# Engine placement of the weight splits and of the last tile's second modulation, and the scheduling of the expert input transposes in the MoE loop

A Trainium2 kernel in Tile, reviewed for correctness before it was run.

## The reference

~~~python
import math
import jax
import jax.numpy as jnp
from jax import lax
import numpy as np
D_MODEL = 1024
BATCH = 1
SEQ = 1024
DEPTH = 1
D_MIX = D_MODEL
HGRN_WIDTH = D_MIX // 2
RET_WIDTH = D_MIX - HGRN_WIDTH
HGRN_HEADS = 4
HGRN_DK = HGRN_WIDTH // HGRN_HEADS
HGRN_DV = HGRN_WIDTH // HGRN_HEADS
RET_HEADS = 4
RET_DK = RET_WIDTH // RET_HEADS
RET_DV = RET_WIDTH // RET_HEADS
CHUNK = 64
ROPE_BASE = 10000.0
PROJ_SIZES = (HGRN_HEADS * HGRN_DK, HGRN_HEADS * HGRN_DK, HGRN_HEADS * HGRN_DV, HGRN_HEADS * HGRN_DV,
              RET_HEADS * RET_DK, RET_HEADS * RET_DK, RET_HEADS * RET_DV, RET_HEADS * RET_DV)
D_PROJ = sum(PROJ_SIZES)
N_GROUPS = 4
EXPERTS_PER_GROUP = 8
N_EXPERTS = N_GROUPS * EXPERTS_PER_GROUP
TOP_K = 2
D_EXPERT = D_MODEL // 2
MOE_BLOCK = 128
DEEPNORM_ALPHA = (2.0 * DEPTH) ** 0.25
DEEPNORM_BETA = (8.0 * DEPTH) ** -0.25
LN_EPS = 1e-5
kernel_name = "hymba_style_hgrn2_retention_hmoe_deepnorm_adaln"
def _layer_norm(x, w=None, b=None):
    xf = x.astype(jnp.float32)
    mu = jnp.mean(xf, axis=-1, keepdims=True)
    var = jnp.mean(jnp.square(xf - mu), axis=-1, keepdims=True)
    y = (xf - mu) * lax.rsqrt(var + LN_EPS)
    if w is not None:
        y = y * w.astype(jnp.float32) + b.astype(jnp.float32)
    return y.astype(x.dtype)
def _head_rms_norm(o, w):
    H, d = o.shape[2], o.shape[3]
    o = o * lax.rsqrt(jnp.mean(jnp.square(o), axis=-1, keepdims=True) + LN_EPS)
    return o * w.astype(jnp.float32).reshape(H, d)
def _head_group_norm(o, w):
    H, d = o.shape[2], o.shape[3]
    mu = jnp.mean(o, axis=-1, keepdims=True)
    var = jnp.mean(jnp.square(o - mu), axis=-1, keepdims=True)
    return (o - mu) * lax.rsqrt(var + LN_EPS) * w.astype(jnp.float32).reshape(H, d)
def _to_chunks(t):
    B, S, H, d = t.shape
    return t.reshape(B, S // CHUNK, CHUNK, H, d).transpose(0, 3, 1, 2, 4)
def _from_chunks(t):
    B, H, N, C, d = t.shape
    return t.transpose(0, 2, 3, 1, 4).reshape(B, N * C, H, d)
def _chunk_state_scan(decay, kv):
    B, H, N, dk, dv = kv.shape
    def step(state, inp):
        d_n, kv_n = inp
        return d_n[..., None] * state + kv_n, state
    s0 = jnp.zeros((B, H, dk, dv), kv.dtype)
    _, s_before = lax.scan(step, s0, (jnp.moveaxis(decay, 2, 0), jnp.moveaxis(kv, 2, 0)))
    return jnp.moveaxis(s_before, 0, 2)
def _hgrn2_chunkwise(q, log_f, k, v):
    C = q.shape[3]
    causal = jnp.tril(jnp.ones((C, C), dtype=bool))
    b = jnp.cumsum(log_f, axis=3)
    q_in = q * jnp.exp(b)
    k_in = k * jnp.exp(-b)
    a = jnp.where(causal, jnp.einsum('bhntd,bhnsd->bhnts', q_in, k_in), 0.0)
    o_intra = jnp.einsum('bhnts,bhnsv->bhntv', a, v)
    b_last = b[:, :, :, -1:, :]
    kv = jnp.einsum('bhnsd,bhnsv->bhndv', k * jnp.exp(b_last - b), v)
    s_before = _chunk_state_scan(jnp.exp(b_last[:, :, :, 0, :]), kv)
    return o_intra + jnp.einsum('bhntd,bhndv->bhntv', q_in, s_before)
def _retention_chunkwise(q, k, v, log_gamma):
    C = q.shape[3]
    idx = jnp.arange(C, dtype=jnp.float32)
    rel = idx[:, None] - idx[None, :]
    causal = rel >= 0
    dmat = jnp.where(causal, jnp.exp(jnp.where(causal, rel, 0.0)[None] * log_gamma[:, None, None]), 0.0)
    scores = jnp.einsum('bhntd,bhnsd->bhnts', q, k) * dmat[None, :, None]
    o_intra = jnp.einsum('bhnts,bhnsv->bhntv', scores, v)
    k_decay = jnp.exp((C - 1.0 - idx)[None, :] * log_gamma[:, None])
    kv = jnp.einsum('bhnsd,bhnsv->bhndv', k * k_decay[None, :, None, :, None], v)
    B, H, N = q.shape[0], q.shape[1], q.shape[2]
    chunk_decay = jnp.broadcast_to(jnp.exp(C * log_gamma)[None, :, None, None], (B, H, N, 1))
    s_before = _chunk_state_scan(chunk_decay, kv)
    q_decay = jnp.exp((idx + 1.0)[None, :] * log_gamma[:, None])
    o_inter = jnp.einsum('bhntd,bhndv->bhntv', q, s_before) * q_decay[None, :, None, :, None]
    return o_intra + o_inter
def _rotary(t, cos, sin):
    half = t.shape[-1] // 2
    t1, t2 = t[..., :half], t[..., half:]
    return jnp.concatenate([t1 * cos - t2 * sin, t1 * sin + t2 * cos], axis=-1)
def _hybrid_mixer(h, positions, w_in, w_out, lb, hgrn_norm_w, ret_norm_w):
    B, S, _ = h.shape
    proj = jnp.einsum('bsd,de->bse', h, w_in).astype(jnp.float32)
    offs = np.cumsum(PROJ_SIZES)[:-1].tolist()
    hq, hf, hi, hg, rq, rk, rv, rg = jnp.split(proj, offs, axis=-1)
    lbh = lb.astype(jnp.float32).reshape(HGRN_HEADS, HGRN_DK)
    z = hf.reshape(B, S, HGRN_HEADS, HGRN_DK)
    log_f = jnp.log(lbh + (1.0 - lbh) * jax.nn.sigmoid(z))
    k_a = (1.0 - lbh) * jax.nn.sigmoid(-z)
    q_a = jax.nn.silu(hq.reshape(B, S, HGRN_HEADS, HGRN_DK))
    v_a = hi.reshape(B, S, HGRN_HEADS, HGRN_DV)
    o_a = _from_chunks(_hgrn2_chunkwise(_to_chunks(q_a), _to_chunks(log_f), _to_chunks(k_a), _to_chunks(v_a)))
    o_a = _head_rms_norm(o_a, hgrn_norm_w) * jax.nn.silu(hg.reshape(B, S, HGRN_HEADS, HGRN_DV))
    inv_freq = jnp.power(ROPE_BASE, -jnp.arange(0, RET_DK, 2, dtype=jnp.float32) / RET_DK)
    ang = positions.astype(jnp.float32)[..., None] * inv_freq
    cos = jnp.cos(ang)[:, :, None, :]
    sin = jnp.sin(ang)[:, :, None, :]
    q_b = _rotary(rq.reshape(B, S, RET_HEADS, RET_DK), cos, sin) * (RET_DK ** -0.5)
    k_b = _rotary(rk.reshape(B, S, RET_HEADS, RET_DK), cos, sin)
    v_b = rv.reshape(B, S, RET_HEADS, RET_DV)
    log_gamma = jnp.log(1.0 - jnp.exp2(-5.0 - jnp.arange(RET_HEADS, dtype=jnp.float32)))
    o_b = _from_chunks(_retention_chunkwise(_to_chunks(q_b), _to_chunks(k_b), _to_chunks(v_b), log_gamma))
    o_b = _head_group_norm(o_b, ret_norm_w) * jax.nn.silu(rg.reshape(B, S, RET_HEADS, RET_DV))
    o = jnp.concatenate([o_a.reshape(B, S, -1), o_b.reshape(B, S, -1)], axis=-1).astype(h.dtype)
    return jnp.einsum('bse,ed->bsd', o, w_out)
def _grouped_experts(x, expert_idx, gates, w_gate, w_up, w_down):
    N, D = x.shape
    K = expert_idx.shape[1]
    E = w_gate.shape[0]
    flat_e = expert_idx.reshape(-1)
    flat_tok = jnp.repeat(jnp.arange(N, dtype=jnp.int32), K)
    flat_g = gates.reshape(-1)
    order = jnp.argsort(flat_e)
    se, stok, sg = flat_e[order], flat_tok[order], flat_g[order]
    counts = jnp.bincount(flat_e, length=E).astype(jnp.int32)
    starts = jnp.cumsum(counts) - counts
    padded = ((counts + MOE_BLOCK - 1) // MOE_BLOCK) * MOE_BLOCK
    pends = jnp.cumsum(padded)
    pstarts = pends - padded
    dest = pstarts[se] + (jnp.arange(N * K, dtype=jnp.int32) - starts[se])
    n_slots = ((N * K + MOE_BLOCK - 1) // MOE_BLOCK) * MOE_BLOCK + E * MOE_BLOCK
    slot_tok = jnp.full((n_slots,), N, dtype=jnp.int32).at[dest].set(stok)
    slot_g = jnp.zeros((n_slots,), x.dtype).at[dest].set(sg)
    n_blocks = n_slots // MOE_BLOCK
    block_start = jnp.arange(n_blocks, dtype=jnp.int32) * MOE_BLOCK
    block_e = jnp.minimum(jnp.searchsorted(pends, block_start, side='right'), E - 1).astype(jnp.int32)
    x_pad = jnp.concatenate([x, jnp.zeros((1, D), x.dtype)], axis=0)
    xb = x_pad[slot_tok].reshape(n_blocks, MOE_BLOCK, D)
    def expert_block(args):
        xblk, e = args
        a = xblk @ w_gate[e]
        u = xblk @ w_up[e]
        return (jax.nn.silu(a) * u) @ w_down[e]
    yb = lax.map(expert_block, (xb, block_e)).reshape(n_slots, D)
    out = jnp.zeros((N + 1, D), x.dtype).at[slot_tok].add(yb * slot_g[:, None])
    return out[:N]
def _hierarchical_moe(h, w_rg, b_rg, w_re, b_re, w_gate, w_up, w_down):
    B, S, D = h.shape
    x = h.reshape(B * S, D)
    g_logits = (x @ w_rg).astype(jnp.float32) + b_rg.astype(jnp.float32)
    g_prob = jax.nn.softmax(g_logits, axis=-1)
    g_star = jnp.argmax(g_logits, axis=-1).astype(jnp.int32)
    p_star = jnp.take_along_axis(g_prob, g_star[:, None], axis=1)
    e_logits = ((x @ w_re).astype(jnp.float32) + b_re.astype(jnp.float32)).reshape(-1, N_GROUPS, EXPERTS_PER_GROUP)
    e_sel = jnp.take_along_axis(e_logits, g_star[:, None, None], axis=1)[:, 0]
    top_v, top_i = lax.top_k(e_sel, TOP_K)
    gates = (p_star * jax.nn.softmax(top_v, axis=-1)).astype(h.dtype)
    expert_idx = (g_star[:, None] * EXPERTS_PER_GROUP + top_i).astype(jnp.int32)
    y = _grouped_experts(x, expert_idx, gates, w_gate, w_up, w_down)
    return y.reshape(B, S, D)
def setup_inputs(seed: int = 0) -> dict:
    key = jax.random.key(seed)
    ks = jax.random.split(key, 24)
    f32 = jnp.float32
    def nrm(k, shape, s):
        return s * jax.random.normal(k, shape, f32)
    beta = DEEPNORM_BETA
    col_scale = jnp.concatenate([
        jnp.full((PROJ_SIZES[0],), 1.0, f32), jnp.full((PROJ_SIZES[1],), 1.0, f32),
        jnp.full((PROJ_SIZES[2],), beta, f32), jnp.full((PROJ_SIZES[3],), 1.0, f32),
        jnp.full((PROJ_SIZES[4],), 1.0, f32), jnp.full((PROJ_SIZES[5],), 1.0, f32),
        jnp.full((PROJ_SIZES[6],), beta, f32), jnp.full((PROJ_SIZES[7],), 1.0, f32)])
    return {
        "x": jax.random.normal(ks[0], (BATCH, SEQ, D_MODEL), f32),
        "c": jax.random.normal(ks[1], (BATCH, D_MODEL), f32),
        "positions": jnp.tile(jnp.arange(SEQ, dtype=jnp.int32)[None, :], (BATCH, 1)),
        "w_ada": nrm(ks[2], (DEPTH, D_MODEL, 6 * D_MODEL), 0.5 * D_MODEL ** -0.5),
        "b_ada": nrm(ks[3], (DEPTH, 6 * D_MODEL), 0.01),
        "w_in": nrm(ks[4], (DEPTH, D_MODEL, D_PROJ), D_MODEL ** -0.5) * col_scale,
        "w_out": nrm(ks[5], (DEPTH, D_MIX, D_MODEL), D_MIX ** -0.5) * beta,
        "hgrn_lb": nrm(ks[6], (DEPTH + 1, HGRN_HEADS * HGRN_DK), 0.1),
        "hgrn_norm_w": 1.0 + nrm(ks[7], (DEPTH, HGRN_HEADS * HGRN_DV), 0.02),
        "ret_norm_w": 1.0 + nrm(ks[8], (DEPTH, RET_HEADS * RET_DV), 0.02),
        "post_ln1_w": 1.0 + nrm(ks[9], (DEPTH, D_MODEL), 0.02),
        "post_ln1_b": nrm(ks[10], (DEPTH, D_MODEL), 0.02),
        "w_rg": nrm(ks[11], (DEPTH, D_MODEL, N_GROUPS), D_MODEL ** -0.5),
        "b_rg": nrm(ks[12], (DEPTH, N_GROUPS), 0.01),
        "w_re": nrm(ks[13], (DEPTH, D_MODEL, N_EXPERTS), D_MODEL ** -0.5),
        "b_re": nrm(ks[14], (DEPTH, N_EXPERTS), 0.01),
        "w_gate": nrm(ks[15], (DEPTH, N_EXPERTS, D_MODEL, D_EXPERT), D_MODEL ** -0.5),
        "w_up": nrm(ks[16], (DEPTH, N_EXPERTS, D_MODEL, D_EXPERT), D_MODEL ** -0.5) * beta,
        "w_down": nrm(ks[17], (DEPTH, N_EXPERTS, D_EXPERT, D_MODEL), D_EXPERT ** -0.5) * beta,
        "post_ln2_w": 1.0 + nrm(ks[18], (DEPTH, D_MODEL), 0.02),
        "post_ln2_b": nrm(ks[19], (DEPTH, D_MODEL), 0.02),
    }
def reference(x, c, positions, w_ada, b_ada, w_in, w_out, hgrn_lb, hgrn_norm_w, ret_norm_w,
              post_ln1_w, post_ln1_b, w_rg, b_rg, w_re, b_re, w_gate, w_up, w_down,
              post_ln2_w, post_ln2_b):
    lb_all = jnp.cumsum(jax.nn.softmax(hgrn_lb.astype(jnp.float32), axis=0), axis=0)
    c_act = jax.nn.silu(c)
    for l in range(DEPTH):
        mod = c_act @ w_ada[l] + b_ada[l]
        shift1, scale1, gate1, shift2, scale2, gate2 = jnp.split(mod, 6, axis=-1)
        h = _layer_norm(x) * (1.0 + scale1[:, None, :]) + shift1[:, None, :]
        y = _hybrid_mixer(h, positions, w_in[l], w_out[l], lb_all[l], hgrn_norm_w[l], ret_norm_w[l])
        x = _layer_norm(DEEPNORM_ALPHA * x + gate1[:, None, :] * y, post_ln1_w[l], post_ln1_b[l])
        h = _layer_norm(x) * (1.0 + scale2[:, None, :]) + shift2[:, None, :]
        y = _hierarchical_moe(h, w_rg[l], b_rg[l], w_re[l], b_re[l], w_gate[l], w_up[l], w_down[l])
        x = _layer_norm(DEEPNORM_ALPHA * x + gate2[:, None, :] * y, post_ln2_w[l], post_ln2_b[l])
    return x
_drawn_inputs = setup_inputs
def setup_inputs(seed=0):
    import zlib
    import numpy as np
    out = dict(_drawn_inputs(seed))
    spreads = {}
    factors = {'b_ada': 8.0,
     'hgrn_lb': 8.0,
     'hgrn_norm_w': 51.068,
     'ret_norm_w': 52.517,
     'post_ln1_w': 8.06,
     'post_ln1_b': 8.195,
     'b_rg': 64.0,
     'b_re': 64.0,
     'post_ln2_w': 8.554,
     'post_ln2_b': 8.264,
     'w_rg': 6.894,
     'w_re': 6.822,
     'w_gate': 6.395,
     'w_up': 5.958,
     'w_down': 5.943}
    for name, (base, spread) in spreads.items():
        noise = np.random.default_rng([zlib.crc32(name.encode()), seed]).standard_normal(out[name].shape)
        drawn = base * np.exp(spread * noise) if base else spread * noise
        out[name] = jnp.asarray(drawn.astype(out[name].dtype))
    for name, factor in factors.items():
        out[name] = (out[name] * factor).astype(out[name].dtype)
    return out
~~~

## The kernel before

This version passed the check below.

Parts that the change does not touch are left out, as marked.

~~~python
import math
from contextlib import ExitStack
from itertools import zip_longest
import concourse.bass as bass
import concourse.tile as tile
from concourse import mybir
from concourse._compat import with_exitstack
from concourse.masks import make_identity
FT = mybir.dt.float32
FR = mybir.dt.float32r
BF = mybir.dt.bfloat16
I32 = mybir.dt.int32
AF = mybir.ActivationFunctionType
OP = mybir.AluOpType
AX = mybir.AxisListType
LNEXP = "natural_log_exp_and_others"
NSTAT = 3
ROOM = ((1, (128, 128)), (2, (128, 64)), (5, (128,)), (6, (96,)), (7, (64,)), (8, (48,)))
DFIRST, DSTEP = 5, 6
AHEAD = 3
LOADS = ((24, 14), (10 ** 6, 11))
U0 = 9
NPE = 6
# ... lines 24 to 30 left out
):
    nc = tc.nc
    T = x.shape[1]
    D = x.shape[2]
    NT = T // 128
    KT = D // 128
    NE = w_gate.shape[1]
    NG = 4
    EPG = NE // NG
    ALPHA = 2.0 ** 0.25
    EPS = 1e-5
    C = 128
    DK = 128
    lgam = [math.log(1.0 - 2.0 ** (-5.0 - h)) for h in range(4)]
    consts = ctx.enter_context(tc.tile_pool(name="consts", bufs=1))
    dram = ctx.enter_context(tc.tile_pool(name="dram", bufs=1, space=bass.MemoryType.DRAM))
    psum = ctx.enter_context(tc.tile_pool(name="psum", bufs=1, space=bass.MemoryType.PSUM))
    big = ctx.enter_context(tc.tile_pool(name="big", bufs=1))
    def stile(dt, name):
        return big.tile([128, 2048], dt, name=name, tag="s", bufs=18)
    def pp(name="pp"):
        return psum.tile([128, 512], FT, name=name, tag="pp", bufs=4)
    def pc(name="pc"):
        return psum.tile([128, 512], FT, name=name, tag="pc", bufs=4)
    mod_s = dram.tile([4, D], FT, name="mod_s")
    o_s = [dram.tile([T // 2, D], FT, name=f"o_s{i}") for i in range(2)]
    h_s = dram.tile([T, D], FT, name="h_s")
    ax_s = dram.tile([T, D], FT, name="ax_s")
# ... lines 59 to 62 left out
    ident = consts.tile([128, 128], FT, name="ident")
    make_identity(nc, ident)
    jp = consts.tile([128, 128], FT, name="jp")
    nc.gpsimd.iota(jp, pattern=[[1, 128]], base=0, channel_multiplier=-1,
                   allow_small_or_imprecise_dtypes=True)
    pcol = consts.tile([128, 1], FT, name="pcol")
    nc.gpsimd.iota(pcol, pattern=[[0, 1]], base=0, channel_multiplier=1,
                   allow_small_or_imprecise_dtypes=True)
    causal = consts.tile([128, 128], FT, name="causal")
    nc.vector.tensor_scalar(causal, jp, 0.0, None, op0=OP.is_ge)
    ones = consts.tile([128, 128], FT, name="ones")
    nc.vector.memset(ones, 1.0)
    eps_c = consts.tile([128, 1], FT, name="eps_c")
    nc.vector.memset(eps_c, EPS)
    xg0 = consts.tile([128, D], FT, name="xg0")
    ogl = xg0.rearrange("p (b c e) -> p b c e", b=2, c=4)
    accx = ctx.enter_context(ExitStack())
    accp = accx.enter_context(tc.tile_pool(name="accp", bufs=1))
    small = accp.tile([32, 128], FT, name="small")
# ... lines 82 to 84 left out
    ccol = accp.tile([128, KT], FT, name="ccol")
    nc.scalar.dma_start(small[16:32, :], b_ada[0, 0:2 * D].rearrange("(j p) -> j p", p=128))
    nc.scalar.dma_start(ccol, c.rearrange("b (p k) -> (b p) k", k=KT))
    csig = accp.tile([128, KT], FT, name="csig")
# ... lines 89 to 93 left out
    cols = consts.tile([128, 32], FT, name="cols")
# ... lines 95 to 98 left out
    lbt = accp.tile([128, 4, 4], FT, name="lbt")
# ... lines 100 to 105 left out
    lb = accp.tile([128, 4], FT, name="lb")
    omlb = accp.tile([128, 4], FT, name="omlb")
    nc.vector.tensor_mul(lb, lbt[:, 1, :], lbt[:, 3, :])
    nc.vector.tensor_scalar(omlb, lb, -1.0, 1.0, op0=OP.mult, op1=OP.add)
    retm = accp.tile([128, 4, 128], FT, name="retm")
    qrow = accp.tile([128, 4, 128], FT, name="qrow")
    kcol = accp.tile([128, 4], FT, name="kcol")
    mcol = accp.tile([128, 4], FT, name="mcol")
    trow = accp.tile([128, 128], FT, name="trow")
    nc.gpsimd.iota(trow, pattern=[[1, 128]], base=1, channel_multiplier=0,
                   allow_small_or_imprecise_dtypes=True)
    lgb = accp.tile([128, 3, 4], FT, name="lgb")
# ... lines 118 to 122 left out
    def ada_acc(j):
        acc = accp.tile([128, D], FT, name="acc", tag="acc", bufs=1)
# ... lines 125 to 141 left out
    sh1 = accp.tile([128, KT], FT, name="sh1")
    sc1 = accp.tile([128, KT], FT, name="sc1")
# ... lines 144 to 156 left out
    mv = accp.tile([128, NT, 2], FT, name="mv")
    rstd = accp.tile([128, NT], FT, name="rstd")
    nmr = accp.tile([128, NT], FT, name="nmr")
    def ln_stats(st_pool, src, mv_out):
        st = st_pool.tile([128, 2, 6], FT, name="st", tag="st", bufs=3)
        for s in range(2):
            nc.vector.bn_stats(st[:, s, :], src[:, s * 512:(s + 1) * 512])
        nc.vector.bn_aggr(mv_out, st.rearrange("p a b -> p (a b)"))
    def rstd_of(dst, var, scale=1.0):
        nc.scalar.activation(dst, var, AF.Ln, bias=eps_c[:dst.shape[0]], scale=scale)
        nc.scalar.activation(dst, dst, AF.Exp, scale=-0.5)
# ... lines 168 to 176 left out
    PASSES = ((0, 0), (0, 1), (1, 0))
    def split(raw, name, eng=nc.vector):
        hi, lo = stile(FR, name + "h"), stile(FR, name + "l")
        nc.scalar.activation(hi, raw, AF.Copy)
        eng.tensor_tensor(lo, raw, hi.bitcast(FT), op=OP.subtract)
        return hi, lo
    later = []
    def granule(col0, col1, eng=nc.vector):
        raw = stile(FT, "wraw")
        rv = raw.rearrange("p (k i e) -> p k i e", k=KT, i=2)
# ... lines 187 to 221 left out
    with tc.tile_pool(name="pA", bufs=1) as pA:
# ... lines 223 to 227 left out
        def ada_first(kp, j):
            if kp == 4:
                return
            ac2 = pA.tile([128, 2, 256], FT, name=f"acs{j}", tag=f"acs{j}", bufs=2)
# ... lines 232 to 251 left out
        def ada_start(j):
            pr = [pA.tile([128, 256], FT, name=f"pr{i}", tag=f"pr{i}", bufs=1) for i in range(5)]
# ... lines 254 to 277 left out
        def h_tile(kt, half, ps):
            v = pA.tile([128, 512], FT, name="v", tag="v", bufs=3)
# ... lines 280 to 342 left out
    with tc.tile_pool(name="pB", bufs=1) as pB:
        def t512(tag, bufs=1, dt=FT):
            return pB.tile([128, 512], dt, name=tag, tag=tag, bufs=bufs)
        def c4(ap):
            return ap.rearrange("p (c t) -> p c t", c=4)
        cosT = pB.tile([128, T], FT, name="cosT", tag="cosT", bufs=1)
        sinT = pB.tile([128, T], FT, name="sinT", tag="sinT", bufs=1)
        aT = []
        for i in range(2):
            a = pB.tile([128, 4, 128], FT, name=f"aT{i}", tag=f"aT{i}", bufs=1)
            nc.gpsimd.memset(a, 0.0)
            aT.append(a)
        def out_tile(u):
            if u["hh"] == 7:
                return ogl[:, u["half"]]
            return pB.tile([128, 4, 128], FT, name="og", tag="og", bufs=2)
# ... lines 359 to 369 left out
        def rope_tables():
            fr = accp.tile([1, 128], FT, name="fr", tag="fr", bufs=1)
# ... lines 372 to 375 left out
            frc = accp.tile([128, 1], FT, name="frc")
# ... lines 377 to 379 left out
            sgn = accp.tile([128, 1], FT, name="sgn")
            nc.gpsimd.memset(sgn[0:64, :], 1.0)
            nc.gpsimd.memset(sgn[64:128, :], -1.0)
            TWO_PI = 2.0 * math.pi
            MAGIC = 1.5 * 2.0 ** 23
# ... lines 385 to 414 left out
        def vg_part(u, cp):
            if cp == 0:
                u["v"] = pB.tile([128, 4, 128], FT, name="v", tag="v", bufs=2)
                u["gs"] = pB.tile([128, 4, 128], FT, name="gs", tag="gs", bufs=2)
# ... lines 419 to 423 left out
        def hgrn_exp(u):
# ... lines 425 to 432 left out
            bs = pB.tile([128, 3, 4], FT, name="bs", tag="bs", bufs=2)
# ... lines 434 to 441 left out
            ebl = pB.tile([128, 4], FT, name="ebl", tag="ebl", bufs=2)
# ... lines 443 to 445 left out
            u["bs"], u["ebl"] = bs, ebl
        def k_tok(u, scale):
            ps = pc()
            n = 3 if u["half"] == 1 else 4
# ... lines 450 to 467 left out
        def mix(u):
# ... lines 469 to 477 left out
            for cc in range(4):
                sl = slice(cc * 128, (cc + 1) * 128)
                first = half == 0 and cc == 0
                S = st.get("S")
                if hgrn and not first:
                    U = pB.tile([128, 128], FT, name="U", tag="SU", bufs=7)
# ... lines 484 to 489 left out
                Sn = pB.tile([128, 128], FT, name="S", tag="SU", bufs=7)
                if hgrn:
                    if first:
                        nc.scalar.activation(Sn, pkv[:, sl], AF.Copy, scale=u["ebl"][:, cc:cc + 1])
                    else:
                        kvs = pB.tile([128, 128], FT, name="kvs", tag="kvs", bufs=2)
# ... lines 496 to 513 left out
        def hgrn_sq(u):
            u["og"] = out_tile(u)
            u["ss"] = pB.tile([128, 4], FT, name="ss", tag="ss", bufs=2)
# ... lines 517 to 546 left out
        def ret_stats(u):
            st6 = pB.tile([128, 4, 6], FT, name="st6", tag="st6", bufs=2)
            u["mv"] = pB.tile([128, 4, 2], FT, name="mv4", tag="mv4", bufs=2)
# ... lines 550 to 552 left out
        def ret_out(u):
            og = out_tile(u)
            rs = pB.tile([128, 4], FT, name="ss", tag="ss", bufs=2)
# ... lines 556 to 574 left out
        def wo_load(i):
            rv = stile(FT, "woraw").rearrange("p (k e) -> p k e", k=2)
            nc.sync.dma_start(rv, wout_v[:, 2 * i:2 * i + 2, :])
            for j in range(2):
                nc.gpsimd.tensor_tensor(rv[:, j, :], rv[:, j, :], g1row, op=OP.mult)
            wor.append(rv)
        def wo_split(i):
            gv = [stile(FR, f"gwo{a}").rearrange("p (k e) -> p k e", k=2) for a in range(2)]
            for j in range(2):
                kt = 2 * i + j
                nc.scalar.activation(gv[0][:, j, :], wor[i][:, j, :], AF.Copy, scale=nw[:, kt:kt + 1])
                nc.vector.scalar_tensor_tensor(gv[1][:, j, :], wor[i][:, j, :], nw[:, kt:kt + 1],
                                               gv[0][:, j, :].bitcast(FT), op0=OP.mult, op1=OP.subtract)
            gout.append(gv)
        oT = []
        def oT_tile(i):
            return stile(FR, f"oT{i}").rearrange("p (a k t) -> p a k t", a=2, k=KT)
        def o_transposed(n, ot):
            for s in range(2):
                ps = pp()
                for j in range(4):
                    kt = 4 * s + j
                    src = ot[:, kt * 128:(kt + 1) * 128] if kt < 7 else ogl[:, n // 4, n % 4, :]
                    nc.tensor.transpose(ps[:, j * 128:(j + 1) * 128], src, ident)
                pv = ps.rearrange("p (k t) -> p k t", k=4)
                sl = slice(4 * s, 4 * s + 4)
                nc.scalar.activation(oT[n % 2][:, 0, sl, :], pv, AF.Copy)
                nc.vector.tensor_sub(oT[n % 2][:, 1, sl, :], pv, oT[n % 2][:, 0, sl, :].bitcast(FT))
        load_head(0, 1)
        prev = None
        sts = {}
        with tc.manual_schedule(engines={mybir.EngineType.Activation}):
            for n in range(17):
# ... lines 608 to 636 left out
                if prev is not None:
                    bk[3](prev)
                if u and fr[2]:
                    fr[2](u)
                if n < 14:
# ... lines 642 to 648 left out
                if n == 13:
                    g1row = accp.tile([128, D], FT, name="g1row", tag="acc", bufs=1)
# ... lines 651 to 653 left out
                if n in (4, 8, 10, 12):
                    j = {4: 2, 8: 3, 10: 4, 12: 5}[n]
                    ada_row(j, aacc, 1.0 if j == 4 else 0.0)
                if n in (13, 14):
                    wo_load(2 * n - 26)
# ... lines 659 to 662 left out
                if n == 15:
                    oT.append(oT_tile(0))
                    ot0 = stile(FT, "ot0")[:, :D - 128]
                    nc.sync.dma_start(ot0, o_s[0][0:128, :D - 128])
                prev = u
    accx.close()
    lgp = ctx.enter_context(tc.tile_pool(name="lgp", bufs=1, reuse_waits="tile"))
    NV = NT * NE
    def rpl(name, shape, dt=FT):
        return lgp.tile(shape, dt, name=name)
# ... lines 673 to 678 left out
    ROW = [rpl(f"row{i}", [128, NT, 128], BF) for i in range(2)]
# ... lines 680 to 705 left out
    eid = lgp.tile([1, NE], I32, name="eid")
    class Stream:
        def __init__(self):
            self.seq, self.at, self.raw, self.hl, self.reg = [], {}, [], [], {}
            for b in range(NE + 1):
                for m, p in ((0, b), (1, b), (2, b - 1)):
                    if 0 <= p < NE:
                        self.at[p, m] = len(self.seq)
                        self.seq += [(p, m, 0), (p, m, 1)]
        def load(self, k, dma=nc.sync):
            while len(self.raw) <= min(k, len(self.seq) - 1):
                b, m, i = self.seq[len(self.raw)]
                e = order[b]
                if e >= NSTAT:
                    if b not in self.reg:
                        self.reg[b] = nc.values_load(eid[0:1, e:e + 1], engines=[mybir.EngineType.SP],
                                                     min_val=0, max_val=NE - 1)
                    e = self.reg[b]
                raw = stile(FT, "mraw")
                dma.dma_start(raw, wstat[m][bass.ds(e, 1), :, i, :].rearrange("o p d -> (o p) d"))
                self.raw.append(raw)
        def split(self, k, eng=nc.vector):
            while len(self.hl) <= min(k, len(self.seq) - 1):
                self.load(len(self.hl))
                k1 = len(self.hl)
                pool = self.seq[k1][1:] == (0, 0) and self.seq[k1][0] > 3
                self.hl.append(split(self.raw[k1], "gm", nc.gpsimd if pool else eng))
        def use(self, b, m, i):
            return self.hl[self.at[b, m] + i]
        def done(self, b, m, i):
            k = self.at[b, m] + i
            self.split(k + 1 + AHEAD)
            self.load(k + next(a for last, a in LOADS if k < last))
    stream = Stream()
    gates = [rpl("gate1", [128, NT]), rpl("gate2", [128, NT])]
    gd = rpl("gd", [128, NT, NG])
    ee = rpl("ee", [128, NT])
    M = [rpl(f"M{i}", [128, NT, NG, EPG]) for i in range(2)]
    Ms = [m.rearrange("p c g i -> p c (g i)") for m in M]
    rk = rpl("rk", [128, NT, NE])
    cnt = rpl("cnt", [128, NE])
    gparts = rpl("gparts", [128, 2, NT, 3], BF)
    def gate_parts(r, dst, src):
        nc.vector.tensor_copy(dst[0], src)
        nc.vector.tensor_sub(r, src, dst[0])
# ... lines 751 to 761 left out
    def gather(gix, xg):
        nc.gpsimd.indirect_dma_start(
            out=xg, out_offset=None, in_=h_s[:, :],
            in_offset=bass.IndirectOffsetOnAxis(ap=gix, axis=0),
            bounds_check=T - 1, oob_is_err=False)
    def table(dst, fact, o0, o1):
        for i in range(2):
            for c in range(NT):
                nc.tensor.matmul(dst, ROW[i][:, c, :], fact[i][:, c, :, o0:o1],
                                 start=(i + c == 0), stop=(i == 1 and c == NT - 1))
    def rank_of(c0, c1, prk):
        cs = slice(c0, c1)
        n = c1 - c0
        tm = [pC.tile([128, n, NE], FT, name=f"tm{i}", tag=("pm", "rem")[i], bufs=1) for i in range(2)]
# ... lines 776 to 791 left out
    NR = NT - 3
    F0, FS = 25, 1
    SPARE = (36, 40, 44)
    def rtile(name, shape):
        return pC.tile([128] + shape, FT, name="r" + name, tag="r" + name, bufs=1)
    def bc(ap, k):
        return ap.unsqueeze(2).to_broadcast([128, ap.shape[1], k])
    def route_choice(c0, c1):
        n = c1 - c0
        cs = slice(c0, c1)
        def first_max(src, k, name):
            m = rtile(name + "m", [n])
# ... lines 804 to 810 left out
            return m, oh
        gm, ohg = first_max(gl[:, cs], NG, "g")
        yield
        em = rtile("em", [n, NG, EPG])
        nc.vector.tensor_mul(em, el[:, cs], ohg.unsqueeze(3).to_broadcast([128, n, NG, EPG]))
        es = rtile("es", [n, EPG])
        nc.vector.tensor_reduce(es, em.rearrange("p c g i -> p c i g"), axis=AX.X, op=OP.add)
        nc.vector.tensor_sub(gd[:, cs], gl[:, cs], bc(gm, NG))
        yield
        v1, oh1 = first_max(es, EPG, "a")
# ... lines 821 to 830 left out
    def route_rank(c0, c1):
        n = c1 - c0
        prk = pc()
        if c0 == 0:
            for j in range(n):
                w = (n - j) * NE
                nc.tensor.matmul(prk[:, j * NE:n * NE], oneb if j else trib,
                                 Mb[:, :n - j].rearrange("p c e -> p (c e)"), start=(j == 0), stop=(j == n - 1),
                                 skip_group_check=True)
        else:
            for g in range(n + 1):
                pg = prk[:, g * NE:(g + 1) * NE]
                if g < n:
                    nc.tensor.matmul(pg, trib, Mb[:, c0 + g], start=True, stop=False)
                for c in range(g):
                    nc.tensor.matmul(pg, oneb, Mb[:, c0 + c], start=(g == n and c == 0), stop=False)
                nc.tensor.matmul(pg, oneb, Mbs, start=False, stop=True)
        return prk[:, :n * NE].rearrange("p (c e) -> p c e", c=n), prk[:, n * NE:(n + 1) * NE]
    def route_keep(c0, c1, prk):
# ... lines 850 to 853 left out
    with tc.tile_pool(name="pC", bufs=1, reuse_waits="tile") as pC:
        loads = {}
        def c_load(n):
            dma = nc.sync if n < 2 else nc.gpsimd
            ot = None
            if n:
                ot = pC.tile([128, D - 128], FT, name="ot", tag="ot", bufs=2)
                (nc.sync if n < 2 else nc.scalar).dma_start(ot, o_s[n // 4][(n % 4) * 128:(n % 4 + 1) * 128, :D - 128])
            xt = pC.tile([128, D], FT, name="xt", tag="xt", bufs=2)
            dma.dma_start(xt, x2[n * 128:(n + 1) * 128, :])
            loads[n] = ot, xt
        c_load(0)
        c_load(1)
        rw = [stile(FT, f"rows{i}").rearrange("p (r d) -> p r d", r=2) for i in range(2)]
        rows = [rw[i // 2][:, i % 2, :] for i in range(4)]
        nc.sync.dma_start(rows[1], bcast_row(post_ln1_w[0], D))
        nc.sync.dma_start(rows[2], bcast_row(post_ln1_b[0], D))
        nc.sync.dma_start(rows[3], bcast_row(mod_s[2], D))
        nc.sync.dma_start(rows[0], bcast_row(mod_s[1], D))
        nc.gpsimd.memset(xg1, 0.0)
        lg = pC.tile([128, NT, 36], FT, name="lg")
        wrt = pC.tile([128, KT, 36], FT, name="wrt")
        brt = pC.tile([128, 36], FT, name="brt")
# ... lines 877 to 882 left out
        Mb = pC.tile([128, NT, NE], BF, name="Mb")
        Mbs = pC.tile([128, NE], BF, name="Mbs")
        fact_s = [pC.tile([128, NT, 2, NSTAT], BF, name=f"fact_s{i}") for i in range(2)]
        hl0 = pC.tile([128, 2, NSTAT], FT, name="hl0")
        oT.append(oT_tile(1))
        def c_in(n):
            ot, xt = loads[n]
# ... lines 890 to 892 left out
        def c_mm(n, xt, at, fill=(), spare=()):
            bb = n % 2
            t = pC.tile([128, D], FT, name="t", tag="t", bufs=2)
            py = [pp(), pp()]
            todo = [(s, kt, wa, xa) for s in range(2) for kt in range(KT) for wa, xa in PASSES]
            if n == NT - 1:
                todo.sort(key=lambda r: r[1] // 2)
            cnt_ = [0, 0]
            for s, kt, wa, xa in todo:
                sl = slice(s * 512, (s + 1) * 512)
                nc.tensor.matmul(py[s], oT[bb][:, xa, kt, :], gout[kt // 2][wa][:, kt % 2, sl],
                                 start=(cnt_[s] == 0), stop=(cnt_[s] == 3 * KT - 1))
# ... lines 905 to 907 left out
                now = sum(cnt_)
                if now in at:
                    at[now]()
                if fill and now >= F0 and (now - F0) % FS == 0:
                    next(fill, None)
                if now in SPARE and spare:
                    spare.pop(0)()
            for _ in fill:
                pass
            return t
        def c_st1(t):
            m1 = pC.tile([128, 2], FT, name="m1", tag="m1", bufs=2)
            r1 = pC.tile([128, 1], FT, name="r1", tag="r1", bufs=2)
            ln_stats(pC, t, m1)
            rstd_of(r1, m1[:, 1:2])
            return m1, r1
        def c_ln1(t, m1, r1):
            nc.vector.scalar_tensor_tensor(t, t, m1[:, 0:1], rows[1], op0=OP.subtract, op1=OP.mult)
            nc.vector.scalar_tensor_tensor(t, t, r1, rows[2], op0=OP.mult, op1=OP.add)
        def c_st2(t):
            m2 = pC.tile([128, 2], FT, name="m2", tag="m2", bufs=2)
            r2 = pC.tile([128, 1], FT, name="r2", tag="r2", bufs=2)
            ln_stats(pC, t, m2)
            rstd_of(r2, m2[:, 1:2])
            return m2, r2
        def h_store(n):
            nc.sync.dma_start(h_s[n * 128:(n + 1) * 128, :], h2t[n])
        h2t = {}
        def c_h2(n, t, m2, r2):
            h2 = pC.tile([128, D], FT, name="h2", tag="h2", bufs=2)
            h2t[n] = h2
            nc.vector.scalar_tensor_tensor(h2, t, m2[:, 0:1], rows[3], op0=OP.subtract, op1=OP.mult)
            if n == NT - 1:
                dr = pC.tile([128, 128], FT, name="dr", tag="dr", bufs=1)
                nc.scalar.activation(dr, ident, AF.Copy, scale=r2)
                ps = [pp(), pp()]
                for s in range(2):
                    sl = slice(s * 512, (s + 1) * 512)
                    nc.tensor.matmul(ps[s], ones[0:1, :], rows[0][0:1, sl], start=True, stop=False)
                    nc.tensor.matmul(ps[s], dr, h2[:, sl], start=False, stop=True)
                for s in range(2):
                    nc.scalar.activation(h2[:, s * 512:(s + 1) * 512], ps[s], AF.Copy)
                return
            nc.vector.scalar_tensor_tensor(h2, h2, r2, rows[0], op0=OP.mult, op1=OP.add)
            if n < NT - 2:
                h_store(n)
        def ax_store(n):
            nc.sync.dma_start(ax_s[n * 128:(n + 1) * 128, :], xts[n])
        def c_ax(n, t):
            nc.scalar.activation(xts[n], t, AF.Copy, scale=ALPHA)
            if n < NT - 2:
                ax_store(n)
        def c_out(t):
            hT2 = pC.tile([128, KT, 128], FT, name="hT2", tag="hT2", bufs=1)
            for s in range(2):
                ps = pc()
                for j in range(4):
                    nc.tensor.transpose(ps[:, j * 128:(j + 1) * 128], t[:, 4 * s + j::KT], ident)
                nc.scalar.activation(hT2[:, 4 * s:4 * s + 4, :].rearrange("p k t -> p (k t)"), ps, AF.Copy)
            return hT2
        def c_logits(hT2):
# ... lines 969 to 979 left out
        def lg1b(n, r1):
            nc.vector.scalar_tensor_tensor(lg[:, n, :], lg[:, n, :], r1, wsum[:, 2], op0=OP.mult, op1=OP.subtract)
        def c_lg2(n, m2, r2):
            lg2a(n, m2)
            lg2b(n, r2)
        def lg2a(n, m2):
            nc.vector.scalar_tensor_tensor(lg[:, n, :], wsum[:, 1], m2[:, 0:1], lg[:, n, :], op0=OP.mult, op1=OP.add)
        def lg2b(n, r2):
            nc.vector.scalar_tensor_tensor(lg[:, n, :], lg[:, n, :], r2, brt, op0=OP.mult, op1=OP.add)
        mcol = pC.tile([128, 4, KT], FT, name="mcol")
        for i, src in enumerate((mod_s[1], mod_s[2], post_ln1_b[0], post_ln1_w[0])):
            nc.sync.dma_start(mcol[:, i, :], src.rearrange("(p k) -> p k", k=KT))
        wsh = pC.tile([128, KT, 36], FT, name="wsh", tag="pm", bufs=1)
        wred = pC.tile([128, 4, 36], FT, name="wred", tag="rem", bufs=1)
        wsum = pC.tile([128, 4, 36], FT, name="wsum")
        nc.vector.tensor_scalar(mcol[:, 1, :], mcol[:, 1, :], -1.0, None, op0=OP.mult)
        for i in range(4):
            w = wrt if i % 2 else wsh
            nc.vector.tensor_mul(w, wrt, mcol[:, i, :].unsqueeze(2).to_broadcast([128, KT, 36]))
            nc.vector.tensor_reduce(wred[:, i, :], w.rearrange("p k e -> p e k"), axis=AX.X, op=OP.add)
        def w_sums():
            ps = pc()
            nc.tensor.matmul(ps[:, :144], ones, wred.rearrange("p i e -> p (i e)"), start=True, stop=True)
            nc.vector.tensor_copy(wsum.rearrange("p i e -> p (i e)"), ps[:, :144])
            nc.vector.tensor_add(brt, brt, wsum[:, 0])
# ... lines 1005 to 1018 left out
        E = mybir.EngineType
        chosen = route_choice(0, NR)
        choose = lambda: next(chosen, None)
        spare = {2: [lambda: stream.split(0)], 4: [lambda: (stream.split(1), stream.load(3))],
                 5: [choose, choose], 6: [choose, lambda: (choose(), choose()), lambda: list(chosen)]}
        for n in range(NT - 1):
            if n == 2:
                scope.enter_context(tc.manual_schedule(engines={E.Activation, E.DVE, E.Pool, E.PE, E.SP}))
            def ahead():
# ... lines 1028 to 1030 left out
                if n == 1:
                    w_sums()
            at = {3 * KT: ahead}
            if n:
                at[U0] = lambda: outer(n - 1)
            t = us[n] = c_mm(n, xts[n], at, logits(n - 1) if n else (), spare.get(n))
            s1[n] = c_st1(t)
            if n == 1:
# ... lines 1039 to 1049 left out
        def ranks0():
# ... lines 1051 to 1053 left out
            route_keep(0, NR, prk)
            with nc.allow_low_precision("counts of at most 8"):
                nc.vector.tensor_reduce(Mbs, Mb[:, :NR].rearrange("p c e -> p e c"), axis=AX.X, op=OP.add)
        us[n] = c_mm(n, xts[n], {U0: ranks0}, logits(a))
# ... lines 1058 to 1063 left out
        pl = drain(c_logits(hT[n]))
        nc.vector.scalar_tensor_tensor(t, t, m1[:, 0:1], rows[1], op0=OP.subtract, op1=OP.mult)
        nc.vector.scalar_tensor_tensor(t, t, r1, rows[2], op0=OP.mult, op1=OP.add)
        s2[n] = c_st2(t)
        lg1a(n, pl, m1)
# ... lines 1069 to 1085 left out
        route_keep(NR, NT, prk)
        stream.split(2)
        for x_ in (gd, ee):
            nc.scalar.activation(x_, x_, AF.Exp)
    pG = ctx.enter_context(tc.tile_pool(name="pG", bufs=1, reuse_waits="tile"))
    g2row = pG.tile([128, D], FT, name="g2row", tag="g2row", bufs=1)
    nc.sync.dma_start(g2row, bcast_row(mod_s[3], D))
    rtx = ctx.enter_context(ExitStack())
    rt = rtx.enter_context(tc.tile_pool(name="rt", bufs=1, reuse_waits="tile"))
    def rtl(name, shape, dt=FT):
        return rt.tile(shape, dt, name=name)
# ... lines 1097 to 1104 left out
    def moe_xT(B):
        n = B["n"]
        xT = pG.tile([128, 2, KT, 128], FR, name="xT", tag="xT", bufs=2)[:, :, :, :n]
# ... lines 1108 to 1116 left out
    def moe_gu(Bs, get, between=lambda: None, last=lambda: None):
        def products(m, B):
# ... lines 1119 to 1129 left out
            if m == 0:
                B["ac"] = pG.tile([128, 512], FT, name="ac", tag="ac", bufs=2)[:B["n"]]
# ... lines 1132 to 1143 left out
    def moe_aT(B):
# ... lines 1145 to 1147 left out
        aTt = pG.tile([128, 2, 4, 128], FR, name="aTt", tag="aTt", bufs=2)[:, :, :, :n]
# ... lines 1149 to 1152 left out
    def moe_down(Bs, get, ahead=lambda: None):
        for B in Bs:
# ... lines 1155 to 1157 left out
            for i in range(2):
                gv = [t.rearrange("p (k f) -> p k f", k=2) for t in get(2, i, False)]
                for s in range(2):
                    for ft in range(2):
                        for wa, xa in PASSES:
                            nc.tensor.matmul(py[s], aTt[:, xa, 2 * i + ft, :], gv[wa][:, ft, s * 512:(s + 1) * 512],
                                             start=(n[s] == 0), stop=(n[s] == 11))
                            n[s] += 1
                if i == 0 and B is Bs[-1]:
                    get(2, 0, True)
            if B is Bs[-1]:
                ahead()
            y = state["pM"].tile([128, D], FT, name="y", tag="y", bufs=2)[:B["n"]]
            for s in range(2):
                sl = slice(s * 512, (s + 1) * 512)
                nc.vector.scalar_tensor_tensor(y[:, sl], py[s], B["gt"], g2row[:B["n"], sl], op0=OP.mult, op1=OP.mult)
            nc.gpsimd.indirect_dma_start(
                out=ax_s[:, :], out_offset=bass.IndirectOffsetOnAxis(ap=B["gix"][:, :1], axis=0),
                in_=y, in_offset=None, bounds_check=T - 1, oob_is_err=False, compute_op=OP.add)
            if B is Bs[-1]:
                get(2, 1, True)
# ... lines 1179 to 1185 left out
    TWO = sorted(doubles)
    assert TWO == list(range(NSTAT, NSTAT + len(TWO))) and len(TWO) <= 3
    def fetch(t, do=True):
        if t >= len(flat):
# ... lines 1190 to 1192 left out
        n = room[o][q]
        col = NE + TWO.index(o) if q else o
        blocks[b, q] = moe_gather(gixs[:n, col:col + 1], gats[:n, col:col + 1], n, do)
    def tiles_of(b):
        return [blocks[b, q] for q in range(len(room[order[b]]))]
    def xT_of(t):
        if t < len(flat):
            moe_xT(blocks[flat[t]])
            if t != 1:
                fetch(t + 2)
    fetch(0, False)
    fetch(1, False)
    og_ = rpl("og_", [128, NE])
    def places():
# ... lines 1207 to 1213 left out
    def order_of():
        nc.vector.tensor_scalar(og_, og_, float(NSTAT), None, op0=OP.add)
        nc.vector.tensor_copy(og_[:, :NSTAT], iot[:, :NSTAT])
        os_ = rtl("os_", [128, NE])
        nc.vector.tensor_mul(os_[:NE], og_[:NE], ident[:NE, :NE])
        oc = rtl("oc", [128, 1])
        nc.vector.tensor_reduce(oc[:NE], os_[:NE], axis=AX.X, op=OP.add)
# ... lines 1221 to 1241 left out
    fact2 = [pG.tile([128, NT, 5, len(TWO)], BF, name=f"fact2{i}") for i in range(2)]
    NTW = len(TWO)
    def facts(pi, c0, o0, o1):
        w = o1 - o0
        v = [pi[:, k * w:(k + 1) * w] for k in range(5)]
        sc = pG.tile([128, 3, w], FT, name=f"sc{c0}")
# ... lines 1248 to 1264 left out
    def all_slots():
        pi = pc()
        table(pi[:, :5 * NE], fact, 0, NE)
        for i in range(2):
            nc.scalar.activation(fact2[i], fact[i][:, :, :, NSTAT:NSTAT + NTW], AF.Copy)
        facts(pi, 0, 0, NE)
    def more_rows():
        for i in range(2):
            nc.vector.tensor_scalar(rank[i], rank[i], -128.0, None, op0=OP.add)
            row_of(i, slice(0, NT))
    def more_slots():
        pi = pc()
# ... lines 1277 to 1279 left out
    os_ = order_of()
    xT_of(0)
    order_out(os_)
    stream.split(3)
    stream.load(13)
    cov = rpl("cov", [128, NE])
# ... lines 1286 to 1290 left out
    def rest():
# ... lines 1292 to 1299 left out
        for q in range(1, NT - 1):
            nc.vector.scalar_tensor_tensor(nb, cnt, 128.0 * q, nb, op0=OP.is_gt, op1=OP.add)
        nc.vector.tensor_tensor_scan(oend, ones[:, :NE], nb, 0.0, op0=OP.mult, op1=OP.add)
        nc.vector.tensor_sub(ost, oend, nb)
        nc.vector.scalar_tensor_tensor(ost, ost, 128.0, cov, op0=OP.mult, op1=OP.subtract)
        nc.vector.tensor_copy(nov_i, oend[:, NE - 1:NE])
        nc.vector.memset(jt, 0.0)
    getw = [(lambda m, i, done, b=b: (stream.done if done else stream.use)(b, m, i)) for b in range(NE)]
    at = {f: t for t, f in enumerate(flat)}
    for b in range(NE):
        for B in tiles_of(b - 1) if b > 1 else []:
            moe_aT(B)
        def between():
            if b == 1:
                moe_aT(blocks[0, 0])
                all_facts()
            if (b, 1) in at:
                xT_of(at[b, 1])
        def last():
            if b == 1:
                all_slots()
                fetch(3)
        def ahead():
            if b == 2:
                more_slots()
            if b == 1:
                rtx.close()
                state["pM"] = ctx.enter_context(tc.tile_pool(name="pM", bufs=1, reuse_waits="tile"))
            elif b == NE - 1:
                moe_aT(blocks[b, 0])
        moe_gu(tiles_of(b), getw[b], between, last)
        if b == 2:
            more_rows()
        if b < NE - 1:
            xT_of(at[b + 1, 0])
        if b == 0:
            getw[0](1, 1, True)
            route_gates()
        else:
            if b == NE - 6:
                rest()
            getw[b](1, 1, True)
            moe_down(tiles_of(b - 1), getw[b - 1], ahead)
    moe_down(tiles_of(NE - 1), getw[NE - 1])
    pM = state["pM"]
    scope.close()
    lw = stile(FT, "lw").rearrange("p (n d) -> p n d", n=2)
    gl = [stile(FR, f"gl{i}") for i in range(8)]
    lPm = [t.rearrange("p (c t) -> p c t", c=NT) for t in stile(BF, "lPm").rearrange("p (i d) -> i p d", i=2)]
    lr_ = [stile(FT, f"lraw{i}") for i in range(4)]
    axt = [stile(FT, f"axt{i}").rearrange("p (n d) -> p n d", n=2) for i in range(NT // 2)]
    for n in range(2):
        nc.sync.dma_start(lw[:, n, :], bcast_row((post_ln2_w, post_ln2_b)[n][0], D))
    nov = nc.values_load(nov_i[0:1, 0:1], min_val=0, max_val=40)
    with tc.For_i(0, nov, 1):
        codes, infov = [], []
        for i in range(2):
            tv = lr_[i][:, :NV].rearrange("p (c e) -> p c e", c=NT)
            r = pM.tile([128, NT], FT, name="lr", tag="lr", bufs=1)
            cd = pM.tile([128, NT], FT, name=f"cd{i}", tag=f"cd{i}", bufs=1)
# ... lines 1360 to 1365 left out
            nc.vector.tensor_scalar(cd, cd, -1.0, None, op0=OP.add)
            codes.append(cd.unsqueeze(2))
            iv = pM.tile([128, NT, 5], BF, name=f"iv{i}", tag=f"iv{i}", bufs=1)
            for k in range(2):
                nc.vector.tensor_copy(iv[:, :, k], tok[:, :, k])
            gate_parts(pM.tile([128, NT], FT, name="lgr", tag="lgr", bufs=1),
                       [iv[:, :, 2 + k] for k in range(3)], gates[i])
            infov.append(iv)
        le = causal[:, :NE]
        ej = pM.tile([128, 1], FT, name="ej", tag="ej", bufs=1)
        wix = pM.tile([128, 2], I32, name="wix", tag="wix", bufs=1)
# ... lines 1377 to 1389 left out
        sc = pM.tile([128, 8], FT, name="sc", tag="sc", bufs=1)
        gix = pM.tile([128, 1], I32, name="gix", tag="gix", bufs=1)
        gt = pM.tile([128, 1], FT, name="gt", tag="gt", bufs=1)
# ... lines 1393 to 1396 left out
        B = moe_gather(gix, gt, 128)
        def get(m, i, done):
                k = 2 * m + i
                if done:
                    return
                raw = lr_[k % 4]
                nc.gpsimd.indirect_dma_start(
                    out=raw[:], out_offset=None, in_=wviews[m],
                    in_offset=bass.IndirectOffsetOnAxis(ap=wix[:, i:i + 1], axis=0))
                hi, lo = gl[2 * (k % 4)], gl[2 * (k % 4) + 1]
                nc.scalar.activation(hi, raw, AF.Copy)
                nc.vector.tensor_sub(lo, raw, hi.bitcast(FT))
                return hi, lo
        moe_xT(B)
# ... lines 1411 to 1415 left out
    with tc.manual_schedule(engines={E.Activation, E.DVE, E.Pool, E.PE}):
        psb = {}
        def bias(n):
            psb[n] = [(pp if n // 2 % 2 else pc)() for _ in range(2)]
            for s in range(2):
                nc.tensor.matmul(psb[n][s], ident, lw[:, 1, s * 512:(s + 1) * 512], start=True, stop=False)
        lns = {}
        def stats(n):
            t = axt[n // 2][:, n % 2, :]
            m1 = pM.tile([128, 2], FT, name="m1", tag="m1", bufs=NT)
            r1 = pM.tile([128, 2], FT, name="r1", tag="r1", bufs=NT)
# ... lines 1427 to 1429 left out
        def norm(n):
            t, m1, r1 = lns[n]
            nc.vector.reciprocal(r1[:, 0:1], r1[:, 0:1])
            if n < NPE:
                nc.gpsimd.tensor_scalar(r1[:, 1:2], m1[:, 0:1], r1[:, 0:1], -1.0, op0=OP.mult, op1=OP.mult)
                nc.scalar.activation(t, t, AF.Identity, bias=r1[:, 1:2], scale=r1[:, 0:1])
        def weigh(n, eng):
            t, m1, r1 = lns[n]
            eng.tensor_tensor(t, t, lw[:, 0, :], op=OP.mult)
            for s in range(2):
                nc.tensor.matmul(psb[n][s], ident, t[:, s * 512:(s + 1) * 512], start=False, stop=True)
        def put(n):
            t = lns[n][0]
            for s in range(2):
                nc.scalar.activation(t[:, s * 512:(s + 1) * 512], psb[n][s], AF.Copy)
            nc.sync.dma_start(out2[n * 128:(n + 1) * 128, :], t)
        def whole(n, parts):
            t, m1, r1 = lns[n]
            w = D // parts
            for s in range(parts):
                sl = slice(s * w, (s + 1) * w)
                nc.vector.scalar_tensor_tensor(t[:, sl], t[:, sl], m1[:, 0:1], lw[:, 0, sl],
                                               op0=OP.subtract, op1=OP.mult)
# ... lines 1453 to 1455 left out
        V, P = nc.vector, nc.gpsimd
# ... lines 1457 to 1463 left out
_INS = ["x", "c", "positions", "w_ada", "b_ada", "w_in", "w_out", "hgrn_lb", "hgrn_norm_w", "ret_norm_w",
        "post_ln1_w", "post_ln1_b", "w_rg", "b_rg", "w_re", "b_re", "w_gate", "w_up", "w_down",
        "post_ln2_w", "post_ln2_b"]
def kernel(**inputs):
# ... lines 1468 to 1471 left out
    from concourse.bass_utils import run_bass_kernel_spmd as _run
    nc = _bacc.Bacc("TRN2", target_bir_lowering=False, num_devices=1)
    arrays, args = {}, []
    for name in _INS:
        a = _np.ascontiguousarray(inputs[name])
        arrays[f"in_{name}_dram"] = a
        args.append(nc.dram_tensor(f"in_{name}_dram", a.shape, _mybir.dt.from_np(a.dtype), kind="ExternalInput").ap())
    args.append(nc.dram_tensor("out_0_dram", inputs["x"].shape, _mybir.dt.float32, kind="ExternalOutput").ap())
# ... lines 1480 to 1484 left out
~~~

## The change

The change simplifies engine placement. All hi/lo weight splits in the expert stream go to the vector engine, and the last token tile forms `h2` with the same two vector instructions as the other tiles, dropping the diagonal matmul through PSUM. It also moves the transposition of the next expert's tokens into the middle of the current expert's gate/up products, where the PE and the copies overlap better. Experts with two tiles keep the old place, because their second tile already uses that position.

~~~diff
--- before.py
+++ after.py
@@ -727,10 +727,9 @@
         def split(self, k, eng=nc.vector):
             while len(self.hl) <= min(k, len(self.seq) - 1):
                 self.load(len(self.hl))
                 k1 = len(self.hl)
-                pool = self.seq[k1][1:] == (0, 0) and self.seq[k1][0] > 3
-                self.hl.append(split(self.raw[k1], "gm", nc.gpsimd if pool else eng))
+                self.hl.append(split(self.raw[k1], "gm", eng))
         def use(self, b, m, i):
             return self.hl[self.at[b, m] + i]
         def done(self, b, m, i):
             k = self.at[b, m] + i
@@ -936,19 +935,8 @@
         def c_h2(n, t, m2, r2):
             h2 = pC.tile([128, D], FT, name="h2", tag="h2", bufs=2)
             h2t[n] = h2
             nc.vector.scalar_tensor_tensor(h2, t, m2[:, 0:1], rows[3], op0=OP.subtract, op1=OP.mult)
-            if n == NT - 1:
-                dr = pC.tile([128, 128], FT, name="dr", tag="dr", bufs=1)
-                nc.scalar.activation(dr, ident, AF.Copy, scale=r2)
-                ps = [pp(), pp()]
-                for s in range(2):
-                    sl = slice(s * 512, (s + 1) * 512)
-                    nc.tensor.matmul(ps[s], ones[0:1, :], rows[0][0:1, sl], start=True, stop=False)
-                    nc.tensor.matmul(ps[s], dr, h2[:, sl], start=False, stop=True)
-                for s in range(2):
-                    nc.scalar.activation(h2[:, s * 512:(s + 1) * 512], ps[s], AF.Copy)
-                return
             nc.vector.scalar_tensor_tensor(h2, h2, r2, rows[0], op0=OP.mult, op1=OP.add)
             if n < NT - 2:
                 h_store(n)
         def ax_store(n):
@@ -1314,8 +1302,10 @@
                 moe_aT(blocks[0, 0])
                 all_facts()
             if (b, 1) in at:
                 xT_of(at[b, 1])
+            elif b < NE - 1:
+                xT_of(at[b + 1, 0])
         def last():
             if b == 1:
                 all_slots()
                 fetch(3)
@@ -1329,9 +1319,9 @@
                 moe_aT(blocks[b, 0])
         moe_gu(tiles_of(b), getw[b], between, last)
         if b == 2:
             more_rows()
-        if b < NE - 1:
+        if b < NE - 1 and (b, 1) in at:
             xT_of(at[b + 1, 0])
         if b == 0:
             getw[0](1, 1, True)
             route_gates()
~~~

## The check

The check is the build for the chip, then a run in the instruction-level simulator with its race detector on. The run must end, and the outputs must be finite and agree with the reference within bounds. The ways it can end:

A. it passes
B. a data race: two accesses to the same memory (SBUF, PSUM or DRAM) that nothing orders, a PSUM bank conflict among them
C. a semaphore race: a wait that different increments can meet, or an increment or clear that is not ordered with a wait and can change what the wait sees
D. deadlock or hang: instructions wait on each other for ever, whether the build finds the cycle, the simulator stops, or the run times out
E. NaN or inf turns up in an output or on the way
F. wrong values: finite, but they differ from the reference by more than the check allows
G. a read of memory that was never written or still holds another tile's data, or an access out of bounds
H. the build refuses the kernel: no space, an operand or instruction that the hardware rules do not allow, or a check of the builder such as low-precision accumulation
I. the chip stops the program with an error

## The review, before the run

**Riskiest place: `xT_of` called from `between()`.** The call is more than a transpose. It also runs `if t != 1: fetch(t + 2)`, which starts a gather indexed by `gixs[:n, col:col+1]`. So the move changes when gathers are issued relative to the code that writes their indices.

Trip by trip, with the first three blocks static (`NSTAT = 3`) and single-tiled, so `flat` starts (0,0), (1,0), (2,0):
- **Before the loop.** `fetch(0, False)` and `fetch(1, False)` run, then `xT_of(0)` issues `fetch(2)`. These use columns 0 to 2, the static slots, which are ready early.
- **b = 0.** `between()` now takes the `elif` and calls `xT_of(1)`. The `t != 1` guard suppresses `fetch(3)`, because column indices beyond the static experts do not exist yet. This trip is safe.
- **b = 1.** `between()` runs `moe_aT(blocks[0, 0])` and `all_facts()`. Since (1,1) is not in `at`, it then calls `xT_of(at[2, 0])`, which is `xT_of(2)`. Here t = 2 passes the guard and `fetch(4)` is issued.
- **Still b = 1.** `last()` runs afterwards. Only there does `all_slots()` do the `table` matmuls and `facts(pi, 0, 0, NE)`, followed by `fetch(3)`.

In the old code `xT_of(2)` ran after `moe_gu` returned, hence after `last()`. `fetch(4)` then saw finished columns. Now it is traced first.

Tile 4 belongs to a non-static expert, so its column is at least 3, or `NE + ...` for a second tile. `all_facts()` appears to prepare the `fact` operands, not the slot indices. The slot table itself is made in `all_slots()`.

Tile derives dependencies from program order. A gather traced before the write of its indices gets no wait on that write; the write only waits for the gather. `tc.manual_schedule` does not repair this. The gather therefore reads `gixs` entries that nothing has written.

What the read finds depends on omitted lines. The pool `lgp` opens right after `accx.close()`, so its space was probably used by earlier tiles, and the simulator should refuse the read. If `gixs` is prefilled somewhere, the gather fetches the wrong rows or skips them (`oob_is_err=False`), and block 4 computes on wrong tokens with finite wrong values. `fetch(4)` also precedes `fetch(3)`, which could disturb buffer alternation inside `moe_gather`, but that comes later.

**Checked and found safe**
- Later trips: `xT_of(3)` at b = 2 finds `blocks[3, 0]` from `last()` at b = 1. Its `fetch(5)` follows `all_slots()`. With doubles starting at block 8 (`NSTAT` plus `DFIRST = 5`), the first second-tile column is fetched from `xT_of(7)` at b = 6, after `more_slots()` at b = 2.
- `xT` slots (`bufs=2`): for single-tile blocks, block b + 1 takes the slot of b − 1, whose products ended in the previous `moe_gu`. For a double, the third transpose still waits until after `moe_gu` through `(b, 1) in at`.
- Coverage: every `xT_of(at[b + 1, 0])` is called exactly once, either by the `elif` or by the post-`moe_gu` condition.
- PSUM: a transpose in `between()` already happened for doubles, so the bank pattern is not new. Removing the two `pp()` tiles of `c_h2` only lowers pressure.
- `c_h2`: `(t - m2) * rows[3] * r2 + rows[0]` equals the removed diagonal matmul plus bias. `rows[0]` is loaded as a full broadcast and is already used that way for the other tiles. `h2` is still not stored for the last two tiles here, as before.
- `split`: the same subtraction runs on another engine, with tags and slot count unchanged.
- Semaphores are generated by Tile; the change adds none by hand.

The place that deserves the least trust is the `elif` in `between()` at b = 1, where `fetch(4)` overtakes `all_slots()`.

Chances: A 6%, B 2%, C 1%, D 4%, E 3%, F 15%, G 66%, H 2%, I 1%.

Forecast: G

## The result

The version read memory that it had not written, or went out of bounds.

~~~text
RuntimeError: Attempt to read data for sbuf tensor gixs_4649 (id: 489) accessed memory that's potentially conflicting with
  - mv_155 (line 157, id: 34)
~~~

## The repair

A later version passed the same check. Against the failing version:

~~~diff
--- before.py
+++ after.py
@@ -1180,19 +1180,19 @@
         o = order[b]
         n = room[o][q]
         col = NE + TWO.index(o) if q else o
         blocks[b, q] = moe_gather(gixs[:n, col:col + 1], gats[:n, col:col + 1], n, do)
     def tiles_of(b):
         return [blocks[b, q] for q in range(len(room[order[b]]))]
     def xT_of(t):
         if t < len(flat):
             moe_xT(blocks[flat[t]])
-            if t != 1:
+            if t not in (1, 2):
                 fetch(t + 2)
     fetch(0, False)
     fetch(1, False)
     og_ = rpl("og_", [128, NE])
     def places():
         key = rtl("key", [128, NE])
         nc.vector.scalar_tensor_tensor(key, cnt, float(NE), iot[:, :NE], op0=OP.mult, op1=OP.subtract)
         nc.vector.memset(key[:, :NSTAT], -float(NE))
         more = rtl("more", [128, NE, NE], BF)
@@ -1303,18 +1303,19 @@
                 all_facts()
             if (b, 1) in at:
                 xT_of(at[b, 1])
             elif b < NE - 1:
                 xT_of(at[b + 1, 0])
         def last():
             if b == 1:
                 all_slots()
                 fetch(3)
+                fetch(4)
         def ahead():
             if b == 2:
                 more_slots()
             if b == 1:
                 rtx.close()
                 state["pM"] = ctx.enter_context(tc.tile_pool(name="pM", bufs=1, reuse_waits="tile"))
             elif b == NE - 1:
                 moe_aT(blocks[b, 0])
         moe_gu(tiles_of(b), getw[b], between, last)
~~~

## Which parts matter

Each of these was run through the same check:

- only the part of the repair at lines 1312 to 1312 (from `def ahead():`) of the failing version: read memory that it had not written, or went out of bounds, as before

## Why

**The fault.** The change adds these two lines to `between()`:

`elif b < NE - 1:`
`xT_of(at[b + 1, 0])`

They move `xT_of` from after `moe_gu(tiles_of(b), getw[b], between, last)` into the middle of it. `xT_of` does not only transpose. It also runs `if t != 1:` and `fetch(t + 2)`, which starts a gather indexed by `gixs[:n, col:col + 1]`.

**Counting the trips.**
- Before the loop, `fetch(0, False)`, `fetch(1, False)` and `xT_of(0)` request tiles 0, 1 and 2.
- At b = 0, `between()` calls `xT_of(1)`. The guard stops `fetch(3)`.
- At b = 1, `between()` runs `all_facts()` and then `xT_of(at[2, 0])`. With the first three blocks single-tiled this is `xT_of(2)`, so `fetch(4)` is issued.
- Later in the same `moe_gu`, `last()` runs `all_slots()`, which builds the slot table, and then `fetch(3)`.

In the passing version `xT_of(2)` came after `moe_gu`, so `all_slots()` preceded `fetch(4)`. In the failing version the order is `fetch(4)`, `all_slots()`, `fetch(3)`. Tile takes dependencies from the traced order, so nothing makes this gather wait for an index write that appears later.

**The message.** The refused read is of `gixs_4649`, and the conflicting tile is `mv_155 (line 157, id: 34)`. `mv` is `accp.tile([128, NT, 2], FT, name="mv")`. `accp` ended at `accx.close()`, and the pool `lgp` was opened directly after it. Part of `gixs` lies on bytes that `mv` once held. By the trip count, its early columns had been written for the first tiles but the column of tile 4 had not, so those bytes still counted as `mv`'s.

**The repair.** It has two parts that work together.
- `if t not in (1, 2):` keeps `xT_of(2)` from issuing `fetch(4)` early. This removes the bad read.
- `fetch(4)` after `fetch(3)` in `last()` issues the gather once `all_slots()` has been traced.

The run of parts shows that the second part alone is not enough. With only the added `fetch(4)` in `last()`, the check failed as before, and by the code the early `fetch(4)` was still there. The guard alone was not run. By the code, tile 4 would then never be put into `blocks`, and `moe_xT(blocks[flat[t]])` would find no entry for it.

This is a cure and not a silencing. The index column is written before the gather reads it, and `fetch(3)` again comes before `fetch(4)`. Later trips are in order: `xT_of(3)` at b = 2 issues `fetch(5)` after `all_slots()`.

**Not concerned.** The repair leaves alone the moved splits on `eng`, the shorter `c_h2`, the `elif` itself and the condition `and (b, 1) in at`. The repaired version passed with all of them.

**Not settled.** The declaration of `gixs`, most of the body of `facts`, the contents of `flat` and `order`, `moe_gather`, and the lines of `moe_gu` that call `between()` and `last()` are left out. The message names neither the column nor the instruction. That it was tile 4's gather rests on the trip count and on the repair, which changes only that gather's place.

## On a chip

Yes, by the code: the gather would run before the index column is written and would take leftover bytes, such as old `mv` statistics, as row numbers. With `oob_is_err=False`, as in the printed `gather`, no error need follow, and that block would compute on wrong or missing token rows, giving wrong values. No chip run is shown, and what happens to rows whose index is out of bounds is not settled here.

## The review in hindsight

The review was right in letter and in cause. The deciding step was to read `xT_of` as more than a transpose and to count the trips: "Here t = 2 passes the guard and `fetch(4)` is issued", followed by the observation that `last()` with `all_slots()` runs afterwards. It also saw that `lgp` opens right after `accx.close()`, so that unwritten bytes would belong to earlier tiles. The message names `mv`, a tile of `accp`, which fits.

At least two links were inferred and not read from printed lines. One is that `all_slots()`, not `all_facts()`, writes the index columns. The other is that tile 4 needs a column of at least 3. The placement of `fetch(3)` directly after `all_slots()` supports both, and the repair agrees with them.

## What to carry to other kernels

When a call is moved earlier, list everything it does, prefetches included, and find the producer of each operand in the new order. A guard such as `if t != 1:` is tuned to the old call sites, so recount which index it must exclude at the new ones. Under Tile, a read that is traced before its write gets no wait on that write. Adding the call in the right place did not help here while the early call remained, as the run of one part showed.
